# A change to a kernel

A Trainium2 kernel in raw Bass. Each change is traced through the code before it is run; then its result is given, and at the end why.

## The inputs

From the reference program:

~~~python
D_MODEL = 2048
BATCH = 1
SEQ = 256
DEPTH = 1
CHUNK = 64
N_BRANCH = 4
BRANCH_WIDTH = D_MODEL // 2
POOL_WIDTH = BRANCH_WIDTH
POOL_WINDOWS = (2, 4, 8, 16)
POOL_GROUP = POOL_WIDTH // len(POOL_WINDOWS)
SSD_INNER = BRANCH_WIDTH
SSD_HEADDIM = 64
SSD_HEADS = SSD_INNER // SSD_HEADDIM
SSD_STATE = 128
SSD_GROUPS = 4
SSD_HPG = SSD_HEADS // SSD_GROUPS
SSD_CONV = 4
SSD_CONV_DIM = SSD_INNER + 2 * SSD_GROUPS * SSD_STATE
SSD_NORM_GROUPS = SSD_GROUPS
HGRN_KDIM = 128
HGRN_HEADS = BRANCH_WIDTH // HGRN_KDIM
HGRN_VDIM = BRANCH_WIDTH // HGRN_HEADS
HGRN_KEY_WIDTH = HGRN_HEADS * HGRN_KDIM
HGRN_VAL_WIDTH = HGRN_HEADS * HGRN_VDIM
MEM_TOKENS = 256
MEM_HEADS = 4
MEM_WIDTH = BRANCH_WIDTH
MEM_HEAD_DIM = MEM_WIDTH // MEM_HEADS
IN_SPLITS = (POOL_WIDTH, SSD_INNER, SSD_CONV_DIM, SSD_HEADS,
             HGRN_KEY_WIDTH, HGRN_KEY_WIDTH, HGRN_VAL_WIDTH, HGRN_VAL_WIDTH,
             MEM_WIDTH, N_BRANCH * D_MODEL)
IN_COLS = sum(IN_SPLITS)
N_EXPERTS = 64
~~~

The reference program's inputs, by name, type and shape:

~~~text
x: float32 [1, 256, 2048]
mem: float32 [1, 256, 2048]
w_in: float32 [1, 2048, 17424]
conv_w: float32 [1, 4, 2048]
conv_b: float32 [1, 2048]
dt_bias: float32 [1, 16]
a_log: float32 [1, 16]
d_skip: float32 [1, 16]
ssd_norm: float32 [1, 1024]
pool_w: float32 [1, 4, 256, 256]
pool_scale: float32 [1, 1024]
hgrn_lb: float32 [1, 1024]
hgrn_norm: float32 [1, 128]
w_mem_kv: float32 [1, 2048, 2048]
w_branch: float32 [1, 4, 1024, 2048]
w_o: float32 [1, 2048, 2048]
ln1_g: float32 [1, 2048]
ln1_b: float32 [1, 2048]
w_router: float32 [1, 2048, 64]
router_bias: float32 [1, 64]
w_exp_gate: float32 [1, 64, 2048, 256]
w_exp_up: float32 [1, 64, 2048, 256]
w_exp_down: float32 [1, 64, 256, 2048]
w_sh_gate: float32 [1, 2048, 256]
w_sh_up: float32 [1, 2048, 256]
w_sh_down: float32 [1, 256, 2048]
ln2_g: float32 [1, 2048]
ln2_b: float32 [1, 2048]
~~~

## The kernel

This version passes the check below. Parts that the changes do not touch are left out, as marked.

~~~python
import concourse.bass as bass
from concourse import mybir
from concourse.alu_op_type import AluOpType as ALU
f32 = mybir.dt.float32
f32r = mybir.dt.float32r
i32 = mybir.dt.int32
u8 = mybir.dt.uint8
ACT = mybir.ActivationFunctionType
AX = mybir.AxisListType
P = 128
D = 2048
S = 256
TT = S // P
KT = D // P
PARTS = 4
UK, UC = 8, 256
HALVES = 9
QMEM, POOL, FGT, QRY, XS, BC, OGATE, VAL, ZG = range(HALVES)
UP = 2 * HALVES
DBLK = D // UC
UM = 12
WC = 512
WK = 4
WBLK = D // WC
UW = 24
OUT_ORDER = ((0, 0), (0, 1), (0, 2), (1, 0), (1, 1), (1, 2), (0, 3), (1, 3),
             (2, 0), (2, 1), (2, 2), (2, 3), (3, 0), (3, 1), (3, 2), (3, 3))
N_X = 4
N_KV = 16
N_P0 = N_X + N_KV
N_M0 = N_P0 + PARTS * UP
N_O0 = N_M0 + DBLK * UM
N_S0 = N_O0 + 2 * DBLK
N_D0 = N_S0 + 4
N_UNITS = N_D0 + 2
LAST = (("o", 0), ("o", 1), ("o", 2), ("o", 3), ("o", 4), ("o", 5), ("s", 0), ("o", 6), ("o", 7), ("s", 1), ("o", 8),
        ("o", 9), ("s", 2), ("o", 10), ("o", 11), ("s", 3), ("o", 12), ("o", 13), ("o", 14), ("o", 15), ("d", 0), ("d", 1))
AT = {w: N_O0 + i for i, w in enumerate(LAST)}
START = 1
RAW, SPLIT = 3, 2
E = 64
TOPK, GROUPS, TOPG = 8, 8, 4
PAIRS = E // 2
CAP = 64
ROUTED_SCALE = 2.5
MASK_SCORE = -1e4
FE = 256
ALPHA = 2.0 ** 0.25
EPS = 1e-5
LEVELS = 9
NP = 28
QUADS = PAIRS // 2
Q4 = 4 * CAP
def build_trunk(nc, units, params, hnorm, wdt, dtb, alog, poolm, poolw, xtok, lnp, wrt, rbias, wgu, wd, out):
    base = 16512
    def at(name, kb, shape, dt=f32):
        return nc.alloc_sbuf_tensor_at(name, shape, dt, offset=base + int(kb * 1024))
# ... lines 58 to 65 left out
    before = at("before", 89.5, [P, P])
# ... lines 67 to 81 left out
    def tmp(name, shape, dt=f32, start=144):
        n = 1
        for d in shape[1:]:
            n *= d
        t = at(name, start + tok[0], shape, dt)
        tok[0] += (n * 4 + 31) // 32 * 32 / 1024
        assert start + tok[0] <= 207.8, (name, tok[0])
        return t
    poolmix = tmp("poolmix", [P, TT, S])
    poolwt = tmp("poolwt", [P, 2, UC])
    upool = tmp("upool", [P, TT, UC])
    dpool = tmp("dpool", [P, 2, S])
    qm = tmp("qm", [P, 2, S])
    vm = tmp("vm", [P, 2, UC])
    prob = tmp("prob", [P, TT, S])
    probT = tmp("probT", [P, 2, S])
    fgate = tmp("fgate", [P, 2 * S])
    fr = tmp("fr", [P, 2, S])
    kk = tmp("kk", [P, 2, S])
    qq = tmp("qq", [P, 2, S])
    blk = [fgate, tmp("blk2", [P, S])] + [tmp(f"blk{2 ** j}", [P, S >> (j - 1)]) for j in range(2, 8)]
    att = tmp("att", [P, 2 * TT, P])
    attx = tmp("attx", [P, 2, P])
    vh = tmp("vh", [P, TT, UC])
    gs = tmp("gs", [P, 2, S])
    th = tmp("th", [P, 2, S])
    up = tmp("up", [P, 4, 3 + S])
    cv = tmp("cv", [P, 4, S])
    tc = tmp("tc", [P, 4, S])
    xt = tmp("xt", [P, TT, UC])
    dec = tmp("dec", [P, 3, 4, P])
    ta = tmp("ta", [P, 3, 4, P])
    cbm = tmp("cbm", [P, 3, P])
    osq, rh, rs = th[:, :, :].rearrange("p a b -> p (a b)"), kk[:, :, :].rearrange("p a b -> p (a b)"), blk[1]
    zs, yss = fr, qq
    wdt_raw = at("wdt_raw", 176, [P, KT * 16])
    wdt_st = at("wdt_split", 177, [P, KT, 2, 16], f32r)
    wdt_hi, wdt_lo = wdt_st[:, :, 0, :], wdt_st[:, :, 1, :]
    dtbias = at("dtbias", 179, [P, 32])
    aneg = at("aneg", 179.25, [P, 32])
    dts = at("dts", 179.5, [P, 8, 32])
    xi = at("xi", 181, [P, 2 * P], i32)
    xf = at("xf", 182, [P, 3, P])
    N_CONST = 14
    yhi = [at(f"yhi{n}", o, [P, UK, S], f32r) for n, o in enumerate((96, 144, 160, 176))]
    ylo = [at(f"ylo{n}", o + 8, [P, UK, S], f32r) for n, o in enumerate((96, 144, 160, 176))]
    ghi = at("merged_hi", 112, [P, KT, S], f32r)
    glo = at("merged_lo", 128, [P, KT, S], f32r)
    sig = at("sig", 192, [P, 2, TT, WC])
    macc = at("macc", 200, [P, TT, WC])
    mtmp = at("mtmp", 204, [P, WC])
    htok = at("h", 144, [P, TT, D])
    lng = [at("ln1_gain", 96, [P, D]), at("ln2_gain", 0, [P, D])]
    lnb = [at("ln1_bias", 104, [P, D]), at("ln2_bias", 8, [P, D])]
    bns = at("bns", 204, [P, TT, 4, 6])
    bna = at("bna", 204.25, [P, TT, 2])
    bnr = at("bnr", 204.5, [P, TT, 4])
    wrt_raw = at("wrt_raw", 192, [P, KT, E])
    hhi = at("hhi", 112, [P, KT, S], f32r)
    hlo = at("hlo", 128, [P, KT, S], f32r)
    hT = at("hT", 128, [P, KT, S])
    s_hi = [at(f"s_hi{j}", (0, 16, 160, 176)[j], [P, UK * UC], f32r) for j in range(4)]
    s_lo = [at(f"s_lo{j}", (8, 24, 168, 184)[j], [P, UK * UC], f32r) for j in range(4)]
    sth = at("sth", 112, [P, 2 * S])
    sact = at("sact", 114, [P, 2 * S])
    shi = at("shi", 116, [P, 2, S], f32r)
    slo = at("slo", 118, [P, 2, S], f32r)
    EE = [P, TT, E]
    score, choice, masked, repl, sel, wsel, rtmp = (at(f"router{j}", 90.5 + j * 0.5, EE) for j in range(7))
    gmax = at("gmax", 94, [P, TT, GROUPS, 8])
    gsum = at("gsum", 200, [P, TT, GROUPS])
    gcmp = at("gcmp", 200.25, [P, TT, GROUPS, GROUPS])
    gcmp2 = at("gcmp2", 200.75, [P, TT, GROUPS, GROUPS])
    gmask = at("gmask", 201.25, [P, TT, GROUPS])
    gpen = at("gpen", 201.5, [P, TT, GROUPS])
    top8 = at("top8", 201.75, [P, TT, 8])
    wsum = at("wsum", 202, [P, TT, 2])
    rbias_t = at("router_bias", 95.25, [P, E])
    glt = at("group_before", 95, [P, GROUPS, GROUPS])
    acc = [at("acc0", 32, [P, D]), at("acc1", 192, [P, D])]
    tok_hi = at("h_tok_hi", 96, [P, TT, D], f32r)
    tok_lo = at("h_tok_lo", 144, [P, TT, D], f32r)
    EP = E + 8
    rank = at("rank", 205.5, [P, TT, EP])
    wgt = at("wgt", 206.25, [P, TT, EP])
    slots = at("slots", 94.75, [P, CAP])
    rounds = at("rounds", 207.25, [P, 1], i32)
    rcnt = at("rcnt", 207.3125, [P, 4])
    wgu_t = [at(f"wgu{c}", (0, 16, 160, 176)[c], [P, 2, 4, 2 * FE]) for c in range(4)]
    wd_t = [at("wd0", 128, [P, 2, D]), at("wd1", 112, [P, 2, D])]
    xg = [at(f"xg{j}", 40 + 16 * j, [P, KT, Q4]) for j in range(2)]
    yehi = at("ye_hi", 72, [P, D], f32r)
    yelo = at("ye_lo", 80, [P, D], f32r)
    pick = at("pick", 200, [P, TT, 4, CAP], f32r)
    pickw = at("pickw", 202, [P, TT, 2, CAP])
    pickT = at("pickT", 203, [P, TT, P], f32r)
    eth = at("eth", 90.5, [P, FE])
    eact = at("eact", 91.5, [P, FE])
    eactT = at("eactT", 92.5, [P, 2, P])
    pickwT = at("pickwT", 93.5, [P, TT * P])
    wslot = at("wslot", 207.5, [P, 1])
    bank = [nc.alloc_psum_tensor(f"bank{b}", [P, 512], f32) for b in range(8)]
    def sem(name):
        return nc.alloc_semaphore(name)
    raw_full = [sem(f"raw_full{s}") for s in range(RAW)]
    hi_done, lo_done, unit_used = sem("hi_done"), sem("lo_done"), sem("unit_used")
    par_in, const_ok, dt_in = sem("par_in"), sem("const_ok"), sem("dt_in")
    mem_read = sem("mem_read")
    lb_e, lb_x = sem("lb_ready"), sem("lb_exp")
    NH = 8
    def cnt(i, per, k):
        return i * per + k
    FIRST = ((mhi, mlo, 0), 0, (mhi, mlo, 1), 1, (xhi, xlo, 0), (xhi, xlo, 1))
    def half_count(p, h):
        return p * UP + (N_KV + 2 * h)
    def dense(pe, n, u, out_bank, act_hi, act_lo, kofs, first, last, tokens_stationary):
        hi, lo = whi[u % SPLIT], wlo[u % SPLIT]
        pe.wait_ge(lo_done, n + 1)
        m = None
        for t in range(2):
            for k in range(UK):
                wh, wl = (w[:, k * UC:(k + 1) * UC] for w in (hi, lo))
                xh, xl = act_hi[:, kofs + k, :], act_lo[:, kofs + k, :]
                for j, (w, x) in enumerate(((wh, xh), (wh, xl), (wl, xh))):
                    if tokens_stationary:
                        lhsT, rhs = x[:, t * P:(t + 1) * P], w
                    else:
                        lhsT, rhs = w[:, t * P:(t + 1) * P], x
                    m = nc.tensor.matmul(out_bank[:, t * UC:(t + 1) * UC], lhsT, rhs,
                                         start=first and t == 0 and k == 0 and j == 0,
                                         stop=last and k == UK - 1 and j == 2, skip_group_check=True)
        m.then_inc(unit_used, 1)
        return m
    def dense_wide(pe, n, u, banks, act_hi, act_lo, kofs, first, last):
        hi, lo = whi[u % SPLIT], wlo[u % SPLIT]
        pe.wait_ge(lo_done, n + 1)
        m = None
        for t in range(TT):
            for k in range(WK):
                wh, wl = (w[:, k * WC:(k + 1) * WC] for w in (hi, lo))
                xh, xl = (x[:, kofs + k, t * P:(t + 1) * P] for x in (act_hi, act_lo))
                for j, (x, w) in enumerate(((xh, wh), (xh, wl), (xl, wh))):
                    m = nc.tensor.matmul(banks[t][:, :], x, w, start=first and k == 0 and j == 0,
                                         stop=last and k == WK - 1 and j == 2)
        m.then_inc(unit_used, 1)
        return m
    names = ("u_ok pmix_in pw_in dp_ps dp_ok yp_ps yp_ok qm_ok vm_ok sc_ps nmx_ok p_ok pn_ok pt_ps pt_ok cx_ps cx_ok "
             "f_exp kk_ok qt_ok lev_ps lev_ok lev_k x_ps x_ok vh_ok gt_ok gs_ok o_ps osq_ok oss_ps ovar_ok osd_ok yh_ok "
             "up_ok cv_ok tc_ok xc_ok xtp_ps xt_ok cb_ps cb_ok ta_ok dec_ps dec_ok g_ok y_ps tz_ok y1_ok ysq_ok "
             "yss_ps yvar_ok ysd_ok ys_ok vch").split()
    s = {n: sem("part_" + n) for n in names}
    dt_ps, dt_e, dt_l, dt_a, dt_w = sem("dt_ps"), sem("dt_e"), sem("dt_l"), sem("dt_a"), sem("dt_w")
    upz = sem("up_zeroed")
    dt_chain = sem("dt_chain")
    mg = {n: sem("merge_" + n) for n in "y0_hi y0_lo y1_hi y1_lo y2_hi y2_lo y3_hi y3_lo gate_ok mul_ok block_ok ch sum_ok tr_ps hi_ok".split()}
    og = {n: sem("out_" + n) for n in
         "x_in res_ok ln_in stats_ok sd_ok nrm_ok scaled_ok tr_ps ht_ok hi_ok lo_ok ln_ch w_in".split()}
    rt = {n: sem("router_" + n) for n in "ps exp_ok sel_ok rk_ps ch rounds_ok ready".split()}
    tk = {n: sem("tokens_" + n) for n in "alpha_ok hi_ok lo_ok".split()}
    sh = {n: sem("shared_" + n) for n in "th_ok a_ok hi_ok lo_ok acc_ok ch dps".split()}
    ex = {n: sem("expert_" + n) for n in
         "gu_free wslot_ok y_split pick_ok pickw_ok ga_ps xg_act xg_dve gu_ps th_ok a_ok ch at_ps at_ok pt_ps pt_ok y_ps y_ok "
         "sc_ps acc_ok zero round_end out_ok g2 d_free".split()}
    gu_full = [sem(f"expert_gu_full{c}") for c in range(4)]
    d_full = [sem(f"expert_d_full{c}") for c in range(2)]
    VC = 35
    def unit_wait(i, per, b, u):
        assert per % RAW == 0
        return (i * (per // RAW) + (b + u) // RAW + 1) * 16
    blkctx = nc.Block()
    block = blkctx.__enter__()
    @block.sync
    def _(sp):
        for u in range(RAW):
            sp.dma_start(raw[u][:, :], units[u]).then_inc(raw_full[u], 16)
        sp.dma_start(wdt_raw[:, :], wdt).then_inc(dt_in, 16)
        sp.dma_start(par[:, :, :], params).then_inc(par_in, 16)
        sp.dma_start(hnw[:, 0:1], hnorm).then_inc(par_in, 16)
        sp.dma_start(dtbias[:, :], dtb).then_inc(par_in, 16)
        sp.dma_start(aneg[:, :], alog).then_inc(par_in, 16)
        with sp.Fori(1, N_UNITS // RAW) as r:
            for u in range(RAW):
                sp.wait_ge(hi_done, r * RAW + (u + 1 - RAW))
                sp.wait_ge(lo_done, r * RAW + (u + 1 - RAW))
                sp.dma_start(raw[u][:, :], units[r * RAW + u]).then_inc(raw_full[u], 16)
        def load_down(pair, it):
            for c in range(2):
                if it is not None:
                    sp.wait_ge(ex["d_free"] if c == 0 else ex["y_ps"], (it if c == 0 else it * 4) + START)
                elif c == 1:
                    sp.wait_ge(sh["dps"], 8)
                sp.dma_start(wd_t[c][:, :, :], wd[pair, c]).then_inc(d_full[c], 16)
        def load_pair(it, pair):
            for c in range(4):
                sp.wait_ge(ex["gu_free"], it * 4 + (c - 3) + START)
                sp.dma_start(wgu_t[c][:, :, :, :], wgu[pair, c]).then_inc(gu_full[c], 16)
            load_down(pair, it)
        for c in range(4):
            sp.wait_ge(unit_used, N_S0 + c + 1 - N_X)
            sp.dma_start(wgu_t[c][:, :, :, :], wgu[0, c]).then_inc(gu_full[c], 16)
        load_down(0, None)
        sp.wait_ge(rt["rounds_ok"], 1)
        with sp.Fori(1, PAIRS) as pair:
            load_pair(pair, pair)
        n_rounds = sp.value_load(rounds[0:1, 0:1], min_val=1, max_val=4)
        with sp.If(n_rounds > 1):
            with sp.Fori(1, n_rounds) as b:
                with sp.Fori(0, PAIRS) as pair:
                    load_pair(b * PAIRS + pair, pair)
        sp.wait_ge(ex["gu_free"], n_rounds * (4 * PAIRS) + START)
        sp.dma_start(lng[1][:, :], lnp[2].partition_broadcast(P)).then_inc(ex["g2"], 16)
        sp.dma_start(lnb[1][:, :], lnp[3].partition_broadcast(P)).then_inc(ex["g2"], 16)
        for t in range(TT):
            for c in range(2):
                sp.wait_ge(og["scaled_ok"], 4 * TT + t * 4 + c * 2 + 2)
                sl = slice(c * 1024, (c + 1) * 1024)
                sp.dma_start(out[t * P:(t + 1) * P, sl], acc[t][:, sl]).then_inc(ex["out_ok"], 16)
        sp.wait_ge(ex["out_ok"], 32 * TT)
    started = [s[n] for n in "cv_ok cx_ps dec_ps dp_ps gs_ok kk_ok o_ps oss_ps p_ok pt_ps sc_ps vh_ok x_ok x_ps y1_ok "
                             "y_ps yh_ok yp_ps ys_ok yss_ps".split()]
    started += [mg[n] for n in "block_ok gate_ok mul_ok".split()] + [og["res_ok"]]
    started += [ex[n] for n in "a_ok acc_ok at_ps d_free ga_ps gu_free pt_ok pt_ps xg_act xg_dve y_ok y_ps y_split".split()]
    @block.gpsimd
    def _(pool):
        for one in started:
            pool.sem_inc(one, START)
        chain = [0]
        def link(ins):
            chain[0] += 1
            ins.then_inc(const_ok, 1)
            pool.wait_ge(const_ok, chain[0])
        link(nc.gpsimd.memset(ones[:, :], 1.0))
        link(nc.gpsimd.memset(ident[:, :], 0.0))
        link(nc.gpsimd.memset(quart[:, :, :], 0.25))
        link(nc.gpsimd.affine_select(out=ident[:, :], in_=ident[:, :], compare_op=ALU.not_equal, fill=1.0, base=0,
                                     pattern=[[-1, P]], channel_multiplier=1))
        link(nc.gpsimd.affine_select(out=later[:, :], in_=ones[:, :], compare_op=ALU.is_gt, fill=0.0, base=0,
                                     pattern=[[-1, P]], channel_multiplier=1))
        link(nc.gpsimd.affine_select(out=upto[:, :], in_=ones[:, :], compare_op=ALU.is_ge, fill=0.0, base=0,
                                     pattern=[[1, P]], channel_multiplier=-1))
        link(nc.gpsimd.affine_select(out=before[:, :], in_=ones[:, :], compare_op=ALU.is_gt, fill=0.0, base=0,
                                     pattern=[[1, P]], channel_multiplier=-1))
        for b in (0, 2):
            link(nc.gpsimd.affine_select(out=quart[:, b, :], in_=quart[:, b, :], compare_op=ALU.is_ge, fill=0.0,
                                         base=0, pattern=[[1, P]], channel_multiplier=-1))
        link(nc.gpsimd.iota(xi[:, 0:P], [[1, P]], base=0, channel_multiplier=0))
        link(nc.gpsimd.iota(xi[:, P:2 * P], [[0, P]], base=0, channel_multiplier=1))
        link(nc.gpsimd.iota(slots[:, :], [[1, CAP]], base=0, channel_multiplier=0, allow_small_or_imprecise_dtypes=True))
        link(nc.gpsimd.memset(glt[:, :, :], 1.0))
        link(nc.gpsimd.affine_select(out=glt[:, :, :], in_=glt[:, :, :], compare_op=ALU.is_gt, fill=0.0, base=0,
                                     pattern=[[1, GROUPS], [-1, GROUPS]], channel_multiplier=0))
        assert chain[0] == N_CONST
        with pool.Fori(0, PARTS) as p:
            pool.wait_ge(s["cx_ps"], p + START)
            pool.wait_ge(mem_read, NH)
            pool.wait_ge(unit_used, 2 * NH)
            nc.gpsimd.tensor_copy(vm[:, :, :], vmem[:, bass.ds(p, 1), :, :].rearrange("p o t c -> p (o t) c"))\
                .then_inc(s["vm_ok"], 1)
        pool.dma_start(rbias_t[:, :], rbias.partition_broadcast(P)).then_inc(og["w_in"], 16)
        pool.wait_ge(unit_used, N_M0 + (WBLK - 1) * UW + 12 - N_X)
        for t in range(TT):
            pool.dma_start(htok[:, t, :], xtok[t * P:(t + 1) * P, :]).then_inc(og["x_in"], 16)
        pool.wait_ge(mg["block_ok"], 2 * WBLK + START)
        pool.wait_ge(unit_used, N_O0 - N_X)
        pool.dma_start(wrt_raw[:, :, :], wrt).then_inc(og["w_in"], 16)
        pool.dma_start(lng[0][:, :], lnp[0].partition_broadcast(P)).then_inc(og["ln_in"], 16)
        pool.dma_start(lnb[0][:, :], lnp[1].partition_broadcast(P)).then_inc(og["ln_in"], 16)
    @block.tensor
    def _(pe):
        def dt_mm():
            pe.wait_ge(dt_w, 2)
            pe.wait_ge(lo_done, len(FIRST))
            for t in range(TT):
                for k in range(KT):
                    sl = slice(t * P, (t + 1) * P)
                    nc.tensor.matmul(bank[7][:, 32 * t:32 * t + 32], xhi[:, k, sl],
                                     wdt_st[:, k, :, :].rearrange("p a h -> p (a h)"), start=k == 0, stop=False,
                                     skip_group_check=True)
                    m = nc.tensor.matmul(bank[7][:, 32 * t:32 * t + 16], xlo[:, k, sl], wdt_hi[:, k, :], start=False,
                                         stop=k == KT - 1, skip_group_check=True)
            m.then_inc(dt_ps, 1)
        for h in range(NH):
            if h >= 3:
                pe.wait_ge(mem_read, h - 2)
            for j in range(2):
                n = N_X + 2 * h + j
                dense(pe, n if h else 2 * j + 1, n, bank[h % 3], mhi, mlo, UK * j, j == 0, j == 1, h >= 4)
            if h == 2:
# ... lines 370 to 403 left out
            def mm(o, a, b, start=True, stop=True, **kw):
                return nc.tensor.matmul(o, a, b, start=start, stop=stop, **kw)
# ... lines 406 to 550 left out
        def merge_turn(b):
            pe.wait_ge(mg["sum_ok"], b + 1)
            for i in range(2):
                for k in range(2):
                    for t in range(TT):
                        m = nc.tensor.transpose(bank[6 + i][:, k * S + t * P:k * S + (t + 1) * P],
                                                macc[:, t, (2 * i + k) * P:(2 * i + k + 1) * P], ident[:, :])
                m.then_inc(mg["tr_ps"], 1)
# ... lines 559 to 574 left out
        def turn(k2):
            b = bank[3 + k2 % 4]
            pe.wait_ge(og["scaled_ok"], (k2 // 2 + 1) * TT)
            if k2 >= 4:
                pe.wait_ge(og["hi_ok"], k2 - 3)
            for j in range(2):
                for t in range(TT):
                    k = 2 * k2 + j
                    mi = nc.tensor.transpose(b[:, j * S + t * P:j * S + (t + 1) * P], htok[:, t, k * P:(k + 1) * P], ident[:, :])
            mi.then_inc(og["tr_ps"], 1)
        def logits(c):
            pe.wait_ge(og["w_in"], 32)
            pe.wait_ge(og["ht_ok"], 2 * c + 2)
            for k in range(4 * c, 4 * c + 4):
                for t in range(TT):
                    mi = nc.tensor.matmul(bank[(7, 2)[t]][:, 0:E], hT[:, k, t * P:(t + 1) * P], wrt_raw[:, k, :],
                                          start=k == 0, stop=k == KT - 1)
            mi.then_inc(rt["ps"], 1)
        def shared(u, t, ks):
            j, out_bank = u // 2, bank[u % 2]
            pe.wait_ge(og["lo_ok"], 4 * j + 4)
            pe.wait_ge(lo_done, AT["s", u] + 1)
            for k in ks:
                wh, wl = (w[:, k * UC + t * P:k * UC + (t + 1) * P] for w in (s_hi[u], s_lo[u]))
                xh, xl = hhi[:, UK * j + k, :], hlo[:, UK * j + k, :]
                for i, (w, x) in enumerate(((wh, xh), (wh, xl), (wl, xh))):
                    mi = nc.tensor.matmul(out_bank[:, t * UC:(t + 1) * UC], w, x, start=j == 0 and t == 0 and k == 0 and i == 0,
                                          stop=j == 1 and k == UK - 1 and i == 2, skip_group_check=True)
            if t == TT - 1 and ks[-1] == UK - 1:
                mi.then_inc(unit_used, 1)
        every = range(UK)
        for k2 in range(4):
            turn(k2)
        logits(0)
        turn(4)
        turn(5)
        logits(1)
        logits(2)
        pe.wait_ge(og["res_ok"], 8 + START)
        shared(0, 0, every)
        turn(6)
        turn(7)
        shared(0, 1, every[:4])
        logits(3)
        shared(0, 1, every[4:])
        for u in range(1, 3):
            for t in range(TT):
                shared(u, t, every)
        shared(3, 0, every)
        pe.wait_ge(rt["sel_ok"], 1)
        nc.tensor.matmul(bank[7][:, 0:E], before[:, :], sel[:, 0, :], start=True, stop=True)
        nc.tensor.matmul(bank[7][:, E:2 * E], before[:, :], sel[:, 1, :], start=True, stop=False)
        nc.tensor.matmul(bank[7][:, E:2 * E], ones[:, :], sel[:, 0, :], start=False, stop=True)
        nc.tensor.matmul(bank[7][:, 2 * E:3 * E], ones[:, :], sel[:, 0, :], start=True, stop=False)
        nc.tensor.matmul(bank[7][:, 2 * E:3 * E], ones[:, :], sel[:, 1, :], start=False, stop=True).then_inc(rt["rk_ps"], 1)
        shared(3, 1, every)
        pe.wait_ge(sh["lo_ok"], 1)
        for j in range(2):
            n = N_D0 + j
            pe.wait_ge(lo_done, AT["d", j] + 1)
            for t in range(TT):
                for c in range(2):
                    i = 4 * j + 2 * t + c
                    b = bank[2 + i % 5]
                    if i >= 5:
                        pe.wait_ge(sh["acc_ok"], i - 4)
                    for f in range(2):
                        sl = slice(f * 1024 + c * 512, f * 1024 + (c + 1) * 512)
                        for jj, (a, w) in enumerate(((shi, whi), (slo, whi), (shi, wlo))):
                            mi = nc.tensor.matmul(b[:, :], a[:, f, t * P:(t + 1) * P], w[n % SPLIT][:, sl],
                                                  start=f == 0 and jj == 0, stop=f == 1 and jj == 2)
                    mi.then_inc(sh["dps"], 1)
        pe.wait_ge(sh["dps"], 8)
        pe.sem_inc(unit_used, 2)
        pe.wait_ge(rt["rounds_ok"], 1)
        pe.wait_ge(sh["acc_ok"], 8)
        n_rounds = pe.value_load(rounds[0:1, 0:1], min_val=1, max_val=4)
        with pe.Fori(0, n_rounds) as b:
            pe.wait_ge(tk["lo_ok"], TT)
            def gather_block(i, j, before):
                pe.wait_ge(ex[("xg_act", "xg_dve")[j % 2]], b * (2 * PAIRS + 4) + before + START)
                for k in range(2):
                    o = bank[j % 2][:, k * Q4:(k + 1) * Q4]
                    sl = slice((2 * i + k) * P, (2 * i + k + 1) * P)
                    for t in range(TT):
                        for x, h in enumerate((tok_hi, tok_lo)):
                            mi = nc.tensor.matmul(o, h[:, t, sl], pick[:, t, :, :].rearrange("p j s -> p (j s)"),
                                                  start=t == 0 and x == 0, stop=t == TT - 1 and x == 1)
                mi.then_inc(ex["ga_ps"], 1)
            def scatter(i, chunks):
                for j in chunks:
                    t, c = j // 4, j % 4
                    pe.wait_ge(ex["acc_ok"], b * (8 * PAIRS + 8) + i * 8 + max(0, j - 1) + START)
                    for x, y in enumerate((yehi, yelo)):
                        mi = nc.tensor.matmul(bank[6 + c % 2][:, :], pickT[:, t, :], y[:, c * 512:(c + 1) * 512],
                                              start=x == 0, stop=x == 1)
                    mi.then_inc(ex["sc_ps"], 1)
            pe.wait_ge(ex["pick_ok"], b * (QUADS + 2) + 1)
            for j in range(8):
                gather_block(j, j, j // 2)
            with pe.Fori(0, PAIRS // 4) as four:
                for u in range(4):
                    pair = four * 4 + u
                    it = b * PAIRS + pair
                    buf, half = xg[u // 2], u % 2
                    if half == 0:
                        pe.wait_ge(ex["xg_act"], b * (2 * PAIRS + 4) + (pair * 2 + 4) + START)
                        pe.wait_ge(ex["xg_dve"], b * (2 * PAIRS + 4) + (pair * 2 + 4) + START)
                    pe.wait_ge(ex["a_ok"], it + START)
                    for c in range(4):
                        pe.wait_ge(gu_full[c], it * 16 + 16)
                        for k in range(4):
                            for j in range(2):
                                mi = nc.tensor.matmul(bank[3][CAP * j:CAP * j + CAP, :],
                                                      buf[:, 4 * c + k, CAP * (2 * half + j):CAP * (2 * half + j + 1)],
                                                      wgu_t[c][:, j, k, :], start=c == 0 and k == 0, stop=c == 3 and k == 3)
                        mi.then_inc(ex["gu_free"], 1)
                    pe.wait_ge(ex["zero"], b * 3 + 3)
                    pe.wait_ge(ex["y_split"], it * 4 + START)
                    pe.wait_ge(ex["pt_ok"], it + START)
                    if half == 0:
                        pe.wait_ge(ex["pick_ok"], b * (QUADS + 2) + (four * 2 + (u // 2 + 2)))
                    for j in range(3):
                        gather_block(4 * half + j, j, pair * 2 + (4 + j // 2))
                        scatter(pair, (2 * j, 2 * j + 1))
                    pe.wait_ge(ex["a_ok"], it + 1 + START)
                    for f in range(2):
                        mi = nc.tensor.transpose(bank[2][:, f * P:(f + 1) * P], eact[:, f * P:(f + 1) * P], ident[:, :])
                    mi.then_inc(ex["at_ps"], 1)
                    gather_block(4 * half + 3, 3, pair * 2 + 5)
                    scatter(pair, (6, 7))
                    pe.wait_ge(ex["at_ok"], it + 1)
                    pe.wait_ge(ex["pickw_ok"], b * (PAIRS + 1) + (pair + 1))
                    for t in range(TT):
                        mi = nc.tensor.transpose(bank[2][:, S + t * P:S + (t + 1) * P],
                                                 pickw[:, t, :, :].rearrange("p j s -> p (j s)"), ident[:, :])
                    mi.then_inc(ex["pt_ps"], 1)
                    for f in range(2):
                        pe.wait_ge(d_full[f], it * 16 + 16)
                        for c in range(4):
                            if f == 0 and c == 2:
                                pe.wait_ge(ex["xg_act"], b * (2 * PAIRS + 4) + (pair * 2 + 6) + START)
                            if f == 0 and c == 3:
                                pe.wait_ge(ex["xg_dve"], b * (2 * PAIRS + 4) + (pair * 2 + 6) + START)
                            for j in range(2):
                                mi = nc.tensor.matmul(bank[(4, 5, 0, 1)[c]][CAP * j:CAP * j + CAP, :],
                                                      eactT[:, f, CAP * j:CAP * j + CAP],
                                                      wd_t[f][:, j, c * 512:(c + 1) * 512], start=f == 0, stop=f == 1)
                            if f == 0 and c == 3:
                                mi.then_inc(ex["d_free"], 1)
                            if f == 1:
                                mi.then_inc(ex["y_ps"], 1)
            pe.wait_ge(ex["y_split"], b * (4 * PAIRS) + 4 * PAIRS + START)
            pe.wait_ge(ex["pt_ok"], b * PAIRS + PAIRS + START)
            scatter(PAIRS, range(8))
    @block.scalar
    def _(act):
        for n, what in enumerate(FIRST):
            act.wait_ge(raw_full[n % RAW], (n // RAW + 1) * 16)
            if what in (0, 1):
                nc.scalar.activation(whi[what][:, :], raw[n % RAW][:, :], ACT.Copy).then_inc(hi_done, 1)
            else:
                h, _, j = what
                nc.scalar.activation(h[:, UK * j:UK * j + UK, :].rearrange("p k t -> p (k t)"), raw[n % RAW][:, :],
                                     ACT.Copy).then_inc(hi_done, 1)
        act.wait_ge(dt_in, 16)
        nc.scalar.activation(wdt_hi, wdt_raw[:, :].rearrange("p (k h) -> p k h", h=16), ACT.Copy).then_inc(dt_w, 1)
        def hi(n, u, count):
            act.wait_ge(raw_full[u % RAW], count)
            act.wait_ge(unit_used, n - N_X - SPLIT + 1)
            nc.scalar.activation(whi[u % SPLIT][:, :], raw[u % RAW][:, :], ACT.Copy).then_inc(hi_done, 1)
        for h in range(NH):
            for j in range(2):
                n = N_X + 2 * h + 2 + j
                hi(n, n, (n // RAW + 1) * 16)
            act.wait_ge(unit_used, 2 * h + 2)
            if h < 4:
                o = kT[:, 2 * h:2 * h + 2, :]
            else:
                o = vmem[:, h - 4, :, :]
            nc.scalar.activation(o, bank[h % 3][:, :].rearrange("p (t c) -> p t c", t=2), ACT.Copy).then_inc(mem_read, 1)
            if h == 0:
                act.wait_ge(par_in, 64)
                nc.scalar.activation(dts[:, 7, :], aneg[:, :], ACT.Exp).then_inc(dt_a, 1)
            if h == 1:
                act.wait_ge(lb_e, 1)
                nc.scalar.activation(small[:, 1, :], small[:, 0, :], ACT.Exp).then_inc(lb_x, 1)
            if h == 3:
                act.wait_ge(dt_e, 1)
                nc.scalar.activation(dts[:, 2, :], dts[:, 1, :], ACT.Exp).then_inc(dt_l, 1)
# ... lines 765 to 770 left out
            def b3(b):
                return bank[b][:, :].rearrange("p (t c) -> p t c", t=2)
# ... lines 773 to 861 left out
        def branch_high(n):
            if n == 1:
                act.wait_ge(s["ys_ok"], 2 * PARTS + START)
                act.wait_ge(s["yss_ps"], PARTS + START)
            if n == 2:
                act.wait_ge(s["yh_ok"], PARTS + START)
            if n == 3:
                act.wait_ge(s["cx_ok"], PARTS)
            nc.scalar.activation(yhi[n][:, :, :], yT[:, n, :, :], ACT.Copy).then_inc(mg[f"y{n}_hi"], 1)
        def merge_act(b, first):
            for u in range(4, UW + 5):
                if u > 4:
                    hi(b * UW + (N_M0 + u), N_M0 + u, unit_wait(b, UW, N_M0, u))
                if u in (5, 11, 17, 23):
                    n = u // 6
                    act.wait_ge(unit_used, b * UW + (N_M0 + 6 * n + 4 - N_X))
                    act.wait_ge(mg["mul_ok"], b * 8 + (0, 0, 2, 4)[n] + START)
                    for t in range(TT):
# ... lines 880 to 890 left out
        with act.Fori(1, WBLK) as b:
            merge_act(b, False)
        act.wait_ge(unit_used, N_O0 - N_X)
        def hi_last(what, j):
            n = AT[what, j]
            act.wait_ge(raw_full[n % RAW], (n // RAW + 1) * 16)
            if what == "o":
                act.wait_ge(unit_used, N_O0 + j - N_X - SPLIT + 1)
                dst = whi[(N_O0 + j) % SPLIT]
            elif what == "s":
                dst = s_hi[j]
            else:
                act.wait_ge(unit_used, N_S0 - 1 + j - N_X)
                dst = whi[(N_D0 + j) % SPLIT]
            nc.scalar.activation(dst[:, :], raw[n % RAW][:, :], ACT.Copy).then_inc(hi_done, 1)
        for what, j in LAST[5:-2]:
            hi_last(what, j)
        def norm_part(k):
            act.wait_ge(og["stats_ok"], k + 1)
            nc.scalar.activation(bnr[:, :, 1:2], bnr[:, :, 0:1], ACT.Sqrt).then_inc(og["sd_ok"], 1)
# ... lines 911 to 926 left out
        nc.scalar.activation(acc[1][:, :], htok[:, 1, :], ACT.Copy, scale=ALPHA).then_inc(tk["alpha_ok"], 1)
        act.wait_ge(unit_used, N_S0 + 3 - N_X)
        nc.scalar.activation(sth[:, :], bank[0][:, :], ACT.Tanh, scale=0.5).then_inc(sh["th_ok"], 1)
        act.wait_ge(lo_done, AT["s", 3] + 1)
# ... lines 931 to 935 left out
        with act.Fori(0, n_rounds) as b:
            def gathered(buf, i, before):
                act.wait_ge(ex["ga_ps"], b * (4 * PAIRS + 8) + before + 1 + START)
                nc.scalar.activation(xg[buf][:, 2 * i:2 * i + 2, :], bank[0][:, :].rearrange("p (k s) -> p k s", k=2),
                                     ACT.Copy).then_inc(ex["xg_act"], 1)
            for j in range(0, 8, 2):
                gathered(0, j, j)
            with act.Fori(0, PAIRS // 4) as four:
                for u in range(4):
                    pair = four * 4 + u
                    it = b * PAIRS + pair
                    buf, half = 1 - u // 2, u % 2
                    act.wait_ge(ex["gu_free"], it * 4 + 4 + START)
                    nc.scalar.activation(eth[:, :], bank[3][:, 0:FE], ACT.Tanh, scale=0.5).then_inc(ex["th_ok"], 1)
                    for j in (0, 2):
                        gathered(buf, 4 * half + j, pair * 4 + (8 + j))
                    act.wait_ge(ex["at_ps"], it + 1 + START)
                    act.wait_ge(ex["y_ps"], it * 4 + START)
                    nc.scalar.activation(eactT[:, :, :], bank[2][:, 0:S].rearrange("p (f s) -> p f s", f=2), ACT.Copy)\
                        .then_inc(ex["at_ok"], 1)
                    act.wait_ge(ex["pt_ps"], it + 1 + START)
                    act.wait_ge(ex["y_split"], it * 4 + START)
                    nc.scalar.activation(pickwT[:, :], bank[2][:, S:2 * S], ACT.Copy, accum_out=wslot[:, :])\
                        .then_inc(ex["wslot_ok"], 1)
                    act.wait_ge(ex["wslot_ok"], it + 1)
                    act.wait_ge(ex["sc_ps"], b * (8 * PAIRS + 8) + (pair * 8 + 8))
                    for c in range(4):
                        act.wait_ge(ex["y_ps"], it * 4 + (c + 1) + START)
                        nc.scalar.activation(yehi[:, c * 512:(c + 1) * 512], bank[(4, 5, 0, 1)[c]][:, :], ACT.Copy,
                                             scale=wslot[:, :]).then_inc(ex["y_ok"], 1)
        norm_part(1)
    @block.vector
    def _(dve):
        V = nc.vector
        def lo(u, n, dst=None, src_hi=None):
            dve.wait_ge(hi_done, n + 1)
            V.tensor_tensor(wlo[u % SPLIT][:, :], raw[u % RAW][:, :], whi[u % SPLIT][:, :].bitcast(f32),
                            ALU.subtract).then_inc(lo_done, 1)
# ... lines 974 to 984 left out
        def link(ins):
            chain[0] += 1
            ins.then_inc(dt_chain, 1)
            dve.wait_ge(dt_chain, chain[0])
        def level_masks(ks):
            for k in ks:
                a, b = xf[:, 1 + k % 2, :], xf[:, 1 + (k + 1) % 2, :]
                link(V.tensor_scalar(b, xf[:, 0, :], float(2 ** (k + 1)), None, ALU.is_ge))
                link(V.tensor_tensor(lmask[:, k, :], a, b, ALU.subtract))
        v, ab, e1, u1, ln1, w1, m1, aa = (dts[:, j, :] for j in range(8))
        lbs, t0, t1 = par[:, :, 24:26], small[:, 0, :].rearrange("p (a b) -> p a b", b=2), \
            small[:, 1, :].rearrange("p (a b) -> p a b", b=2)
        for n in range(N_X + 2, N_P0 + 2):
            lo(n, n)
            if n == 6:
# ... lines 1000 to 1057 left out
            def step(ins):
                c[0] += 1
                ins.then_inc(s["vch"], 1)
                dve.wait_ge(s["vch"], cnt(p, VC, c[0]))
            def b3(b):
                return bank[b][:, :].rearrange("p (t c) -> p t c", t=2)
            def par_of(j):
                return prm[:, j:j + 1]
            def conv(i):
                step(V.tensor_scalar(cv[:, i, :], up[:, i, 3:3 + S], par_of(4 * i + 3), par_of(16 + i), ALU.mult, ALU.add))
                for j in range(2, -1, -1):
                    ins = V.scalar_tensor_tensor(cv[:, i, :], up[:, i, j:j + S], par_of(4 * i + j), cv[:, i, :],
                                                 ALU.mult, ALU.add)
                    if j > 0 or i % 2 == 0:
                        step(ins)
                    else:
                        ins.then_inc(s["cv_ok"], 1)
                        dve.wait_ge(s["cv_ok"], cnt(p, 2, 1 + i // 2) + START)
            def lev_step(ins, k):
                ins.then_inc(s["lev_ok"], 1)
                dve.wait_ge(s["lev_ok"], cnt(p, 17, k))
# ... lines 1079 to 1103 left out
            def flat(t):
                return t[:, :, :].rearrange("p a b -> p (a b)")
# ... lines 1106 to 1215 left out
        def merge_dve(b, first):
            c = [0]
            def mstep(ins):
                c[0] += 1
                ins.then_inc(mg["ch"], 1)
                dve.wait_ge(mg["ch"], b * 5 + c[0])
            for u in range(4, UW + 5):
# ... lines 1223 to 1229 left out
                if u in (7, 13, 19, 25):
                    n = u // 6 - 1
                    dve.wait_ge(unit_used, b * UW + (N_M0 + 6 * n + 6 - N_X))
                    for t in range(TT):
                        dve.wait_ge(mg["gate_ok"], b * 8 + (2 * n + t + 1) + START)
# ... lines 1235 to 1256 left out
        def residual(c, units):
            dve.wait_ge(unit_used, N_O0 + units - N_X)
            for t in range(TT):
                hs = htok[:, t, c * WC:(c + 1) * WC]
                V.scalar_tensor_tensor(hs, hs, ALPHA, bank[(0, 2, 4, 0)[c] + t][:, :], ALU.mult, ALU.add)\
                    .then_inc(og["res_ok"], 1)
        def lo_last(what, j):
            n = AT[what, j]
            h, l = {"o": (whi[(N_O0 + j) % SPLIT], wlo[(N_O0 + j) % SPLIT]), "s": (s_hi[j % 4], s_lo[j % 4]),
                    "d": (whi[(N_D0 + j) % SPLIT], wlo[(N_D0 + j) % SPLIT])}[what]
            dve.wait_ge(hi_done, n + 1)
            V.tensor_tensor(l[:, :], raw[n % RAW][:, :], h[:, :].bitcast(f32), ALU.subtract).then_inc(lo_done, 1)
        lch = [0]
        def lstep(ins):
            lch[0] += 1
            ins.then_inc(rt["ch"], 1)
            dve.wait_ge(rt["ch"], lch[0])
        def chunk_stats(src, c):
            for t in range(TT):
                lstep(V.bn_stats(bns[:, t, c, :], src[t][:, c * 512:(c + 1) * 512]))
        def norm_stats(k):
            for t in range(TT):
                lstep(V.bn_aggr(bna[:, t, :], bns[:, t, :, :]))
            V.tensor_scalar(bnr[:, :, 0:1], bna[:, :, 1:2], EPS, None, ALU.add).then_inc(og["stats_ok"], 1)
            dve.wait_ge(og["sd_ok"], k + 1)
            lstep(V.reciprocal(bnr[:, :, 2:3], bnr[:, :, 1:2]))
        def norm_scale(k, t, sl):
            v = (htok[:, t, :], acc[t])[k][:, sl]
            lstep(V.scalar_tensor_tensor(v, v, bna[:, t, 0:1], lng[k][:, sl], ALU.subtract, ALU.mult))
            V.scalar_tensor_tensor(v, v, bnr[:, t, 2:3], lnb[k][:, sl], ALU.mult, ALU.add).then_inc(og["scaled_ok"], 1)
# ... lines 1287 to 1300 left out
        def h_low(c):
            dve.wait_ge(rt["ps"], c + 1)
            for k2 in (2 * c, 2 * c + 1):
                dve.wait_ge(og["hi_ok"], k2 + 1)
                sl = slice(2 * k2, 2 * k2 + 2)
                V.tensor_tensor(hlo[:, sl, :], hT[:, sl, :], hhi[:, sl, :].bitcast(f32), ALU.subtract).then_inc(og["lo_ok"], 1)
# ... lines 1307 to 1344 left out
        def acc_start(chunks):
            for i in chunks:
                j, t, cc = i // 4, i // 2 % 2, i % 2
                dve.wait_ge(sh["dps"], i + 1)
                sl = slice(j * 1024 + cc * 512, j * 1024 + (cc + 1) * 512)
                dve.wait_ge(tk["alpha_ok"], TT)
                V.tensor_tensor(acc[t][:, sl], acc[t][:, sl], bank[2 + i % 5][:, :], ALU.add).then_inc(sh["acc_ok"], 1)
# ... lines 1352 to 1363 left out
        lstep(V.tensor_scalar(rank[:, :, 0:E], rtmp[:, :, :], 1000.0, None, ALU.subtract))
        dve.wait_ge(unit_used, N_D0 - N_X)
        V.scalar_tensor_tensor(sact[:, :], sact[:, :], 0.5, bank[1][:, :], ALU.mult, ALU.mult).then_inc(sh["a_ok"], 1)
        lstep(V.tensor_reduce(rcnt[:, 0:1], bank[7][:, 2 * E:3 * E], AX.X, ALU.max))
# ... lines 1368 to 1380 left out
        dve.wait_ge(rt["rounds_ok"], 1)
        dve.wait_ge(unit_used, N_UNITS - N_X)
        n_rounds = dve.value_load(rounds[0:1, 0:1], min_val=1, max_val=4)
        with dve.Fori(0, n_rounds) as b:
            def choose(g):
                r = rank[:, :, bass.ds(g * 4, 4)].unsqueeze(3).broadcast_to([P, TT, 4, CAP])
                sl = slots[:, :].unsqueeze(1).unsqueeze(1).broadcast_to([P, TT, 4, CAP])
                V.tensor_tensor(pick[:, :, :, :], sl, r, ALU.is_equal).then_inc(ex["pick_ok"], 1)
            def weigh(g):
                r = rank[:, :, bass.ds(g * 2, 2)].unsqueeze(3).broadcast_to([P, TT, 2, CAP])
                w = wgt[:, :, bass.ds(g * 2, 2)].unsqueeze(3).broadcast_to([P, TT, 2, CAP])
                sl = slots[:, :].unsqueeze(1).unsqueeze(1).broadcast_to([P, TT, 2, CAP])
                V.tensor_tensor(pickw[:, :, :, :], sl, r, ALU.is_equal).then_inc(ex["round_end"], 1)
                dve.wait_ge(ex["round_end"], b * (PAIRS + 2) + (g + 1))
                V.tensor_tensor(pickw[:, :, :, :], pickw[:, :, :, :], w, ALU.mult).then_inc(ex["pickw_ok"], 1)
            def gathered(buf, i, before):
                dve.wait_ge(ex["ga_ps"], b * (4 * PAIRS + 8) + before + 1 + START)
                V.tensor_copy(xg[buf][:, 2 * i:2 * i + 2, :], bank[1][:, :].rearrange("p (k s) -> p k s", k=2))\
                    .then_inc(ex["xg_dve"], 1)
            def add_out(i, chunks):
                for j in chunks:
                    t, c = j // 4, j % 4
                    dve.wait_ge(ex["sc_ps"], b * (8 * PAIRS + 8) + (i * 8 + j + 1))
                    a = acc[t][:, c * 512:(c + 1) * 512]
                    V.tensor_tensor(a, a, bank[6 + c % 2][:, :], ALU.add).then_inc(ex["acc_ok"], 1)
# ... lines 1406 to 1415 left out
            with dve.Fori(0, PAIRS // 4) as four:
                for u in range(4):
                    pair = four * 4 + u
                    it = b * PAIRS + pair
                    buf, half = 1 - u // 2, u % 2
                    dve.wait_ge(ex["th_ok"], it + 1)
                    dve.wait_ge(ex["at_ps"], it + START)
                    V.scalar_tensor_tensor(eact[:, :], eth[:, :], 1.0, bank[3][:, 0:FE], ALU.add, ALU.mult)\
                        .then_inc(ex["ch"], 1)
                    dve.wait_ge(ex["ch"], it + 1)
                    V.scalar_tensor_tensor(eact[:, :], eact[:, :], 0.5, bank[3][:, FE:2 * FE], ALU.mult, ALU.mult)\
                        .then_inc(ex["a_ok"], 1)
                    dve.wait_ge(ex["acc_ok"], b * (8 * PAIRS + 8) + pair * 8 + START)
# ... lines 1429 to 1432 left out
                    add_out(pair, (6, 7))
                    dve.wait_ge(ex["wslot_ok"], it + 1)
                    V.tensor_scalar(pickT[:, :, :], bank[2][:, S:2 * S].rearrange("p (t s) -> p t s", t=TT), 0.0, None,
                                    ALU.is_gt).then_inc(ex["pt_ok"], 1)
                    for c in range(4):
                        dve.wait_ge(ex["y_ok"], it * 4 + (c + 1) + START)
                        sl = slice(c * 512, (c + 1) * 512)
                        V.scalar_tensor_tensor(yelo[:, sl], bank[(4, 5, 0, 1)[c]][:, :], wslot[:, :],
# ... lines 1441 to 1458 left out
    blkctx.__exit__(None, None, None)
def _unit(w):
    return w.reshape(UK, P, UC).transpose(1, 0, 2).reshape(P, UK * UC)
def _wide(w):
    return w.reshape(WK, P, WC).transpose(1, 0, 2).reshape(P, WK * WC)
def _wide_columns(w):
    return [_wide(w[k:k + WK * P]) for k in range(0, w.shape[0], WK * P)]
def _columns(w):
    return [_unit(w[k:k + UK * P]) for k in range(0, w.shape[0], UK * P)]
def kernel(**inputs):
    import numpy as np
    import concourse.bacc as bacc
    from concourse.bass_utils import run_bass_kernel_spmd
    v = {k: np.asarray(a) for k, a in inputs.items()}
    w_in, w_branch = v["w_in"][0], v["w_branch"][0]
    W = PARTS * UC
    o_pool, o_z, o_xbc = 0, W, 2 * W
    o_dt = 4 * W
    o_q, o_f, o_i, o_g, o_mem, o_gate = (o_dt + 16 + W * j for j in range(6))
    tokens = _columns(v["x"][0].T) + _columns(v["mem"][0].T)
    units = []
    for c in range(2 * PARTS):
        kv = _columns(v["w_mem_kv"][0][:, c * UC:(c + 1) * UC])
        units += kv if c else [tokens[2], kv[0], tokens[3], kv[1], tokens[0], tokens[1]]
    for p in range(PARTS):
        for o in (o_mem, o_pool, o_f, o_q, o_xbc):
            units += _columns(w_in[:, o + p * UC:o + (p + 1) * UC])
        o_b, o_c = o_xbc + W + p * P, o_xbc + W + W // 2 + p * P
        units += _columns(np.concatenate([w_in[:, o_b:o_b + P], w_in[:, o_c:o_c + P]], axis=1))
        for o in (o_g, o_i, o_z):
            units += _columns(w_in[:, o + p * UC:o + (p + 1) * UC])
    for b in range(WBLK):
        sl = slice(b * WC, (b + 1) * WC)
        for n in range(4):
            units += _wide_columns(w_in[:, o_gate + n * D:o_gate + (n + 1) * D][:, sl])
            units += _wide_columns(w_branch[n][:, sl])
    gate, up = _columns(v["w_sh_gate"][0]), _columns(v["w_sh_up"][0])
    for what, j in LAST[:-2]:
        if what == "o":
            c, kc = OUT_ORDER[j]
            units.append(_wide(v["w_o"][0][kc * WK * P:(kc + 1) * WK * P, c * WC:(c + 1) * WC]))
        else:
            units.append((gate, up)[j % 2][j // 2])
    for c in range(2):
        w = v["w_sh_down"][0][:, c * 1024:(c + 1) * 1024]
        units.append(w.reshape(2, P, 1024).transpose(1, 0, 2).reshape(P, UK * UC))
    params = np.zeros((P, PARTS, NP), np.float32)
    for p in range(PARTS):
        for t, c in enumerate((p * UC, p * UC + P, W + p * P, W + W // 2 + p * P)):
            params[:, p, 4 * t:4 * t + 4] = v["conv_w"][0][:, c:c + P].T
            params[:, p, 16 + t] = v["conv_b"][0][c:c + P]
        for j in range(2):
            c = p * UC + j * P
            params[:, p, 20 + j] = v["pool_scale"][0][c:c + P]
            params[:, p, 22 + j] = v["ssd_norm"][0][c:c + P]
            params[:, p, 24 + j] = v["hgrn_lb"][0][c:c + P]
            params[:, p, 26 + j] = np.repeat(v["d_skip"][0][4 * p + 2 * j:4 * p + 2 * j + 2], 64)
    pool = np.zeros((PARTS, S, S), np.float32)
    for g in range(PARTS):
        for t in range(S):
            first = max(t + 1 - 2 ** (g + 1), 0)
            pool[g, first:t + 1, t] = 1.0 / (t + 1 - first)
            pool[g, t, t] -= 1.0
    def tiles(w):
        return w.reshape(-1, P, w.shape[-1]).transpose(1, 0, 2)
    gate_up = np.concatenate([v["w_exp_gate"][0], v["w_exp_up"][0]], axis=2)
    arrays = {
        "units": np.stack(units),
        "params": params,
        "hnorm": v["hgrn_norm"][0][:, None],
        "wdt": tiles(w_in[:, o_dt:o_dt + 16]).reshape(P, KT * 16),
        "dtb": np.broadcast_to(np.tile(v["dt_bias"][0], TT), (P, TT * 16)),
        "alog": np.broadcast_to(np.tile(v["a_log"][0], TT), (P, TT * 16)),
        "poolm": pool.reshape(PARTS, TT, P, S).transpose(0, 2, 1, 3),
        "poolw": v["pool_w"][0].reshape(PARTS, 2, P, UC).transpose(0, 2, 1, 3),
        "xtok": v["x"][0],
        "lnp": np.stack([v["ln1_g"][0], v["ln1_b"][0], v["ln2_g"][0], v["ln2_b"][0]]),
        "wrt": tiles(v["w_router"][0]),
        "rbias": v["router_bias"][0],
        "wgu": gate_up.reshape(PAIRS, 2, 4, 4, P, 2 * FE).transpose(0, 2, 4, 1, 3, 5),
        "wd": v["w_exp_down"][0].reshape(PAIRS, 2, 2, P, D).transpose(0, 2, 3, 1, 4),
    }
    arrays = {k: np.ascontiguousarray(a) for k, a in arrays.items()}
    nc = bacc.Bacc("TRN2", target_bir_lowering=False, num_devices=1)
    handles = [nc.dram_tensor(k, a.shape, mybir.dt.from_np(a.dtype), kind="ExternalInput").ap() for k, a in arrays.items()]
    out = nc.dram_tensor("out", (S, D), f32, kind="ExternalOutput").ap()
    build_trunk(nc, *handles, out)
    r = run_bass_kernel_spmd(nc, [arrays], core_ids=[0])
    return r.results[0]["out"].reshape(1, S, D)
~~~

## The check

Each version is built for the chip and then run in the instruction-level simulator with its race detector on. The run must end, and the outputs must be finite and agree with the reference within bounds. A version can fail by a data race, a semaphore race, a deadlock, NaN or inf, wrong values, a read of memory that it has not written, or a refusal by the build. The simulator fills memory that was never written with NaN and refuses most reads of bytes that still belong to an earlier tile. The race detector takes semaphore waits and drains, with what follows from them, as order. Queue order serves between TensorE's matmuls and transposes, except in the row-tile case below; on another engine it does not order a compute instruction's write after an earlier compute instruction's read, whatever the distance. It also counts as data races, when nothing orders them, two engines on one PSUM bank and 32-partition quadrant, reads included; two matmuls from different row tiles of one tiling mode into one bank and quadrant; and two Pool instructions in which different Q7 cores both read or both write the same 16 partitions, the cores being counted from each operand's start partition. A wait on an engine's compute instruction covers its earlier compute instructions. Most reads of SBUF or PSUM bytes last written under another tensor's name are refused, padding included.

## Change 1, to the kernel above

~~~diff
--- before.py
+++ after.py
@@ -167,7 +167,8 @@
     slots = at("slots", 94.75, [P, CAP])
     rounds = at("rounds", 207.25, [P, 1], i32)
     rcnt = at("rcnt", 207.3125, [P, 4])
-    wgu_t = [at(f"wgu{c}", (0, 16, 160, 176)[c], [P, 2, 4, 2 * FE]) for c in range(4)]
+    wgu_row = [at(f"wgu_row{h}", 160 * h, [P, 2, 2, 4, 2 * FE]) for h in range(2)]
+    wgu_t = [wgu_row[c // 2][:, c % 2, :, :, :] for c in range(4)]
     wd_t = [at("wd0", 128, [P, 2, D]), at("wd1", 112, [P, 2, D])]
     xg = [at(f"xg{j}", 40 + 16 * j, [P, KT, Q4]) for j in range(2)]
     yehi = at("ye_hi", 72, [P, D], f32r)
@@ -242,7 +243,7 @@
     ex = {n: sem("expert_" + n) for n in
          "gu_free wslot_ok y_split pick_ok pickw_ok ga_ps xg_act xg_dve gu_ps th_ok a_ok ch at_ps at_ok pt_ps pt_ok y_ps y_ok "
          "sc_ps acc_ok zero round_end out_ok g2 d_free".split()}
-    gu_full = [sem(f"expert_gu_full{c}") for c in range(4)]
+    gu_full = [sem(f"expert_gu_full{h}") for h in range(2)]
     d_full = [sem(f"expert_d_full{c}") for c in range(2)]
     VC = 35
     def unit_wait(i, per, b, u):
@@ -272,13 +273,13 @@
                     sp.wait_ge(sh["dps"], 8)
                 sp.dma_start(wd_t[c][:, :, :], wd[pair, c]).then_inc(d_full[c], 16)
         def load_pair(it, pair):
-            for c in range(4):
-                sp.wait_ge(ex["gu_free"], it * 4 + (c - 3) + START)
-                sp.dma_start(wgu_t[c][:, :, :, :], wgu[pair, c]).then_inc(gu_full[c], 16)
+            for h in range(2):
+                sp.wait_ge(ex["gu_free"], it * 4 + (2 * h - 2) + START)
+                sp.dma_start(wgu_row[h][:, :, :, :, :].rearrange("p a b c d -> p (a b c d)"), wgu[pair, h]).then_inc(gu_full[h], 16)
             load_down(pair, it)
-        for c in range(4):
-            sp.wait_ge(unit_used, N_S0 + c + 1 - N_X)
-            sp.dma_start(wgu_t[c][:, :, :, :], wgu[0, c]).then_inc(gu_full[c], 16)
+        for h in range(2):
+            sp.wait_ge(unit_used, N_S0 + 2 * h + 2 - N_X)
+            sp.dma_start(wgu_row[h][:, :, :, :, :].rearrange("p a b c d -> p (a b c d)"), wgu[0, h]).then_inc(gu_full[h], 16)
         load_down(0, None)
         sp.wait_ge(rt["rounds_ok"], 1)
         with sp.Fori(1, PAIRS) as pair:
@@ -682,7 +683,8 @@
                         pe.wait_ge(ex["xg_dve"], b * (2 * PAIRS + 4) + (pair * 2 + 4) + START)
                     pe.wait_ge(ex["a_ok"], it + START)
                     for c in range(4):
-                        pe.wait_ge(gu_full[c], it * 16 + 16)
+                        if c % 2 == 0:
+                            pe.wait_ge(gu_full[c // 2], it * 16 + 16)
                         for k in range(4):
                             for j in range(2):
                                 mi = nc.tensor.matmul(bank[3][CAP * j:CAP * j + CAP, :],
@@ -1535,7 +1537,7 @@
         "lnp": np.stack([v["ln1_g"][0], v["ln1_b"][0], v["ln2_g"][0], v["ln2_b"][0]]),
         "wrt": tiles(v["w_router"][0]),
         "rbias": v["router_bias"][0],
-        "wgu": gate_up.reshape(PAIRS, 2, 4, 4, P, 2 * FE).transpose(0, 2, 4, 1, 3, 5),
+        "wgu": gate_up.reshape(PAIRS, 2, 2, 2, 4, P, 2 * FE).transpose(0, 2, 5, 3, 1, 4, 6).reshape(PAIRS, 2, P, 32 * FE),
         "wd": v["w_exp_down"][0].reshape(PAIRS, 2, 2, P, D).transpose(0, 2, 3, 1, 4),
     }
     arrays = {k: np.ascontiguousarray(a) for k, a in arrays.items()}
~~~

### Trace

1. The diff, hunk by hunk.
- Allocation: four tensors `wgu{c}` at KiB 0, 16, 160, 176 become two tensors `wgu_row{h}` at `160 * h`, shape `[P, 2, 2, 4, 2 * FE]`; `wgu_t[c]` becomes the view `wgu_row[c // 2][:, c % 2, :, :, :]`.
- Semaphores: `gu_full` goes from four to two.
- `load_pair` on SP: two DMAs per pair, waiting `gu_free >= it * 4 + (2 * h - 2) + START`, each adding 16 to `gu_full[h]`.
- First load on SP: two DMAs, waiting `unit_used >= N_S0 + 2 * h + 2 - N_X`.
- TensorE: `gu_full[c // 2]` is waited on only at even `c`, value `it * 16 + 16`.
- Host: `wgu` gets shape `(PAIRS, 2, P, 32 * FE)`.

2. Bytes. One row is 2·2·4·512·4 = 32768 B = 32 KiB per partition. `wgu_row0` covers KiB 0–32, `wgu_row1` 160–192. The views start at 0, 16, 160, 176, the old addresses. The neighbours `acc[0]` at 32, `tok_lo` at 144–160 and `acc[1]` at 192 touch the edges without overlap. No space is added.

3. Host layout. `gate_up` is (64, 2048, 512), element `[2·pair + j, d, col]`. The old form split d as (c 4, k 4, p 128), so d = 512c + 128k + p. The new reshape has axes 0 pair, 1 j, 2 h, 3 cc, 4 k, 5 p, 6 col, with d = 1024h + 512cc + 128k + p, hence c = 2h + cc. `transpose(0, 2, 5, 3, 1, 4, 6)` gives (pair, h, p, cc, j, k, col). The trailing product is 2·2·4·512 = 8192 = `32 * FE`. The SBUF row flattens `(a b c d)` as (cc, j, k, col). The matmul reads `wgu_t[c][:, j, k, :]` = `wgu_row[c // 2][:, c % 2, j, k, :]`, against `buf[:, 4 * c + k, ...]`, d-tile 4c + k. For c = 3, j = 1, k = 2: h = 1, cc = 1, d = 1024 + 512 + 256 + p = 128·14 + p, and 4·3 + 2 = 14. The indices agree.

4. Operands. Both DMA sides are `[128, 8192]` fp32, contiguous in the last dim, 32 KiB per partition, partition in dim 0, no cast, issued from SP. The Trainium skill, DMA: Bandwidth & Descriptors, names the hazards for such a copy: more than 65,535 descriptors per engine, and rows longer than 64 KiB that split badly. Here 128 partitions spread over 16 engines, 8 rows of 32 KiB each, far from both. The matmul's moving operand is still 512 contiguous fp32 on 128 partitions, with dim 0 stepping one row of 8192 elements.

5. Names. Does anything read `wgu_row` bytes last written under another name? Each DMA writes the whole row under `wgu_row{h}` before the first matmul reads it, so nothing of `s_hi`/`s_lo` remains. Afterwards `lng[1]` (KiB 0–8) and `lnb[1]` (8–16) are written by DMA under their own names behind the unchanged `sp.wait_ge(ex["gu_free"], n_rounds * (4 * PAIRS) + START)`.

6. First load: is the earlier tenant finished? `s_hi[j]`, `s_lo[j]` sit at KiB 0/8, 16/24, 160/168, 176/184, so row 0 overlays shared units 0 and 1, row 1 units 2 and 3. Constants: N_P0 = 20, N_M0 = 92, N_O0 = 188, N_S0 = 204, N_D0 = 208. After the last "o" unit `unit_used` is N_S0 − N_X = 200, and `shared(u, ...)` adds one on its last matmul, in order u = 0..3, giving 201..204. The old waits were 201, 202, 203, 204. The new waits are 202 for h = 0 and 204 for h = 1, the later of each merged pair. A wait of 202 follows the last matmul reading `s_hi[1]`, `s_lo[1]` and covers unit 0's. The ScalarE and VectorE accesses to those buffers precede those matmuls through `pe.wait_ge(lo_done, AT["s", u] + 1)`. Every order the old waits gave is kept.

7. Can the later first wait block something TensorE needs? By then SP has issued all N_UNITS = 210 unit loads. On its way through `shared(0..3)` TensorE needs `lo_done`, `og["lo_ok"]`, `rt["sel_ok"]` and, among others, `og["res_ok"]`, none fed by these DMAs. The old code waited for 204 before `load_down(0, None)` as well, so the point at which `wd_t` loads is the same.

8. Reload against earlier reads. `gu_free` starts at START = 1; the only printed increments are `mi.then_inc(ex["gu_free"], 1)`, one per chunk c. After chunk c of trip it the value is 4·it + c + 2. Loading trip it into row h must follow chunk 2h + 1 of trip it − 1, value 4(it − 1) + 2h + 3 = 4·it + 2h − 1. The wait is `it * 4 + (2 * h - 2) + START` = 4·it + 2h − 1, an exact match.
- it = 1: h = 0 waits 3 (trip 0, chunk 1), h = 1 waits 5 (trip 0, chunk 3).
- it = 16: 63 and 65.
- it = 31: 123 and 125; trip 30 ends at 4·30 + 5 = 125.
- Second round, it = 32: 127 and 129; trip 31 ends at 129.
The increment rides on the chunk's last matmul. The Trainium skill, TensorE: Matmul & The Clock Gate, states that matmuls start and end in program order, so that increment also covers chunk 2h.

9. Read after load. Each trip adds exactly 16 to each `gu_full[h]`, so `it * 16 + 16` is the full count of trip it: 16, 32, …, 512 at it = 31. Chunks 1 and 3 lose their own waits; they read the second half of the row whose single DMA was waited on at c = 0 or c = 2, and they issue after that wait on the TensorE queue. The removed waits guarded only the removed DMAs.

10. Could two DMAs in flight fill one count? The Trainium skill, DMA: Bandwidth & Descriptors, warns of that when two in-flight DMAs share a semaphore. The DMA of trip it + 1 into row h issues after `gu_free >= 4(it + 1) + 2h − 1`, raised by chunk 2h + 1 of trip it, which came after TensorE's wait on `gu_full[h]` for trip it. One DMA per semaphore is in flight, and each increment is ordered behind the previous wait.

11. Deadlock in the loop. SP's order for trip it: row 0 (needs trip it − 1, chunk 1), row 1 (chunk 3), then `load_down`, waiting on `d_free` and `y_ps` of trip it − 1. TensorE in trip it − 1 needs only loads of trip it − 1, all issued earlier on SP. The last gate-up wait of a trip was 4·it + 1 before and is 4·it + 1 now. ScalarE's `act.wait_ge(ex["gu_free"], it * 4 + 4 + START)` still sees four increments per trip. No cycle forms.

12. Left-out lines. The VectorE and ScalarE stretches of the expert loop are partly left out; the printed uses of `gu_full` and `wgu_t` are all updated by the diff.

13. Weighing. Addresses, host layout, names and both semaphore counts agree, and no step led to a fault. The riskiest new access is the 32 KiB reload over two chunks, closed by `sp.wait_ge(ex["gu_free"], it * 4 + (2 * h - 2) + START)`; next is the first load over the shared-expert buffers, closed by `sp.wait_ge(unit_used, N_S0 + 2 * h + 2 - N_X)`. The remaining risk is the builder's handling of the five-dimensional tensor and the larger row. The forecast is a pass.

Verdict before the run: it passes the check (chance of passing: 91 in 100).

### Result

The version passed the check. It also gave the right result on a Trainium2 chip.

## Why change 1 passed

A near version read memory that it had not written, or went out of bounds:

~~~text
RuntimeError: Attempt to read data for sbuf tensor wgu0_177 (id: 134) accessed memory that's potentially conflicting with
  - wgu_row0_181 (line 57, 
~~~

From that version to this one:

~~~diff
--- before.py
+++ after.py
@@ -168,6 +168,6 @@
     rounds = at("rounds", 207.25, [P, 1], i32)
     rcnt = at("rcnt", 207.3125, [P, 4])
-    wgu_t = [at(f"wgu{c}", (0, 16, 160, 176)[c], [P, 2, 4, 2 * FE]) for c in range(4)]
-    wgu_row = [at(f"wgu_row{h}", 160 * h, [P, 2 * 2 * 4 * 2 * FE]) for h in range(2)]
+    wgu_row = [at(f"wgu_row{h}", 160 * h, [P, 2, 2, 4, 2 * FE]) for h in range(2)]
+    wgu_t = [wgu_row[c // 2][:, c % 2, :, :, :] for c in range(4)]
     wd_t = [at("wd0", 128, [P, 2, D]), at("wd1", 112, [P, 2, D])]
     xg = [at(f"xg{j}", 40 + 16 * j, [P, KT, Q4]) for j in range(2)]
@@ -276,9 +276,9 @@
             for h in range(2):
                 sp.wait_ge(ex["gu_free"], it * 4 + (2 * h - 2) + START)
-                sp.dma_start(wgu_row[h][:, :], wgu[pair, h]).then_inc(gu_full[h], 16)
+                sp.dma_start(wgu_row[h][:, :, :, :, :].rearrange("p a b c d -> p (a b c d)"), wgu[pair, h]).then_inc(gu_full[h], 16)
             load_down(pair, it)
         for h in range(2):
             sp.wait_ge(unit_used, N_S0 + 2 * h + 2 - N_X)
-            sp.dma_start(wgu_row[h][:, :], wgu[0, h]).then_inc(gu_full[h], 16)
+            sp.dma_start(wgu_row[h][:, :, :, :, :].rearrange("p a b c d -> p (a b c d)"), wgu[0, h]).then_inc(gu_full[h], 16)
         load_down(0, None)
         sp.wait_ge(rt["rounds_ok"], 1)
~~~

The merge could most easily have broken at the name under which the gate-up weights are written and read. Here only `wgu_row` is allocated, and `wgu_t = [wgu_row[c // 2][:, c % 2, :, :, :] for c in range(4)]` makes the four chunks views of it. The DMA into `wgu_row[h][:, :, :, :, :].rearrange(...)` and the matmul operand `wgu_t[c][:, j, k, :]` therefore name one tensor.

The near version allocated `wgu{c}` at KiB 0, 16, 160, 176 and, separately, `wgu_row{h}` over the same bytes (0–32, 160–192). Its DMA wrote `wgu_row[h][:, :]`, while the readers still used `wgu{c}`. The message shows this pair: a read of `wgu0_177` conflicting with `wgu_row0_181`, likely the first gate-up matmul of pair 0. The rule comes from the check and the message, not from a skill page: most reads of bytes last written under another tensor's name are refused. The addresses match, so harm on a chip is not indicated (not run). In the kernel before the change each `wgu_t[c]` was filled by its own DMA under its own name.

The orders hold by count: row h reloads at `gu_free` = 4·it + 2h − 1, raised by chunk 2h + 1 of the previous trip, and the first loads wait for `unit_used` 202 and 204. The chip run also gave the right result.

The trace in hindsight. No step that the verdict rests on is false; step 12 is wrong only in placing left-out lines in ScalarE's expert loop, which is printed whole (the lines left out there stand just before it). Steps 1 and 5 decided it together: `wgu_t[c]` is a view of `wgu_row`, the point where the near version failed, and each row is written whole under `wgu_row{h}` before its first read; steps 6, 8 and 10 closed the ordering risks. Step 6 takes the value 200 of `unit_used` after the last "o" unit, and step 7 the independence of `og["lo_ok"]` and `rt["sel_ok"]` from these DMAs, partly from left-out lines; step 12 flagged the expert-loop gaps. The result settles step 13's doubt: the builder accepts the five-dimensional tensor and the 32 KiB row.

To carry over. When several small SBUF buffers are merged into one larger DMA destination, check that the readers use views of the tensor the DMA writes rather than separate allocations at the same address, and that each merged wait equals the later of the waits it replaces.
